# A change to a kernel

A Trainium2 kernel in Tile. Each change is traced through the code before it is run; then its result is given, and at the end why.

## The inputs

From the reference program:

~~~python
D_MODEL = 2048
BATCH = 1
SEQ = 256
DEPTH = 2
DEC_BATCH = 8
DEC_SEQ = 4
PAST_LEN = 2048
PAGE_SIZE = 128
N_MIXERS = 2
N_CONV_LAYERS = (DEPTH + 1) // 2
N_SSM_LAYERS = DEPTH // 2
N_META = 16
D_CONV = D_MODEL
CONV_WIDTH = 3
SSM_GROUP_WIDTH = 16
SSM_GROUPS = D_MODEL // SSM_GROUP_WIDTH
SSM_STATE = 64
D_FF = 4 * D_MODEL
NORM_EPS = 1e-6
kernel_name = "hybrid_shortconv_s5_decoder_step"
~~~

The reference program's inputs, by name, type and shape:

~~~text
x_prompt: float32 [1, 256, 2048]
x_sample: float32 [8, 4, 2048]
state_conv: float32 [1, 8, 2, 2048]
state_ssm_re: float32 [1, 8, 128, 64]
state_ssm_im: float32 [1, 8, 128, 64]
meta_tokens: float32 [16, 2048]
norm_mixer: float32 [2, 2048]
norm_mlp: float32 [2, 2048]
norm_final: float32 [2048]
conv_w_in: float32 [1, 2048, 6144]
conv_w: float32 [1, 3, 2048]
conv_w_out: float32 [1, 2048, 2048]
ssm_lambda_re: float32 [1, 128, 64]
ssm_lambda_im: float32 [1, 128, 64]
ssm_log_step: float32 [1, 128]
ssm_b_re: float32 [1, 128, 64, 16]
ssm_b_im: float32 [1, 128, 64, 16]
ssm_c_re: float32 [1, 128, 16, 64]
ssm_c_im: float32 [1, 128, 16, 64]
ssm_d: float32 [1, 2048]
ssm_glu_w_a: float32 [1, 2048, 2048]
ssm_glu_w_b: float32 [1, 2048, 2048]
mlp_w_up: float32 [2, 2048, 8192]
mlp_w_down: float32 [2, 8192, 2048]
~~~

## The kernel

This version passes the check below. Parts that the changes do not touch are left out, as marked.

~~~python
import math
from contextlib import ExitStack
import concourse.bass as bass
import concourse.tile as tile
from concourse import mybir
from concourse.masks import make_identity
F32 = mybir.dt.float32
F32R = mybir.dt.float32r
I32 = mybir.dt.int32
AF = mybir.ActivationFunctionType
ALU = mybir.AluOpType
PSUM = bass.MemoryType.PSUM
DRAM = bass.MemoryType.DRAM
P = 128
D = 2048
DFF = 8192
NT = D // P
NK = 76
NP = 68
NS = 8
NM = 4
NL = NK - NM
N0 = 4 * NK
N1 = 4 * NL
EPS = 1e-6
LOOK = 2
NRAW = 4
PARTS = (6, 10)
NPHASE1 = 4
class WeightStream:
    def __init__(self, nc, pool, slots):
        self.nc, self.pool, self.slots = nc, pool, slots
        self.raw, self.split = {}, {}
        self.idx = 0
        self.ndma = 0
        self.nprep = 0
    def dma_to(self, n):
        while self.ndma < min(n, len(self.slots)):
            r = self.pool.tile([P, 2, 512], F32, tag="raw", name="raw", bufs=NRAW)
            self.nc.sync.dma_start(out=r, in_=self.slots[self.ndma][0])
            self.raw[self.ndma] = r
            self.ndma += 1
    def prep_to(self, n):
        while self.nprep < min(n, len(self.slots)):
            i = self.nprep
            self.dma_to(i + 1)
            r = self.raw.pop(i)
            hi = self.pool.tile([P, 2, 512], F32R, tag="whi", name="whi", bufs=3)
            lo = self.pool.tile([P, 2, 512], F32R, tag="wlo", name="wlo", bufs=3)
            self.nc.scalar.activation(out=hi, in_=r, func=AF.Copy)
            eng = self.nc.gpsimd if self.slots[i][1] == "pool" else self.nc.vector
            eng.tensor_tensor(out=lo, in0=r, in1=hi.bitcast(F32), op=ALU.subtract)
            self.split[i] = (hi, lo)
            self.nprep += 1
    def take(self):
        i = self.idx
        self.prep_to(i + LOOK + 1)
        self.dma_to(i + LOOK + 1 + NRAW)
        self.idx += 1
        return self.split.pop(i)
def build(ctx, tc, I, O, dbg=None):
    nc = tc.nc
    V, S, G, T = nc.vector, nc.scalar, nc.gpsimd, nc.tensor
    cp = ctx.enter_context(tc.tile_pool(name="cp", bufs=1))
    wp = ctx.enter_context(tc.tile_pool(name="wp", bufs=1))
    rp = ctx.enter_context(tc.tile_pool(name="rp", bufs=1))
    tp = ctx.enter_context(tc.tile_pool(name="tp", bufs=2))
    pp = ctx.enter_context(tc.tile_pool(name="pp", bufs=1, space=PSUM))
    dp = ctx.enter_context(tc.tile_pool(name="dp", bufs=1, space=DRAM))
    ctx.enter_context(tc.manual_schedule())
    def psum():
        return pp.tile([P, 512], F32, tag="ps", name="ps", bufs=7)
    def psum1():
        return pp.tile([P, 512], F32, tag="px", name="px", bufs=1)
    slots = []
    def wslot(w, k0, c0, eng="dve"):
        slots.append((w[k0 * P:(k0 + 2) * P, c0:c0 + 512].rearrange("(t p) c -> p t c", p=P), eng))
    def wgroup(w, kts, c0, eng="dve"):
        for k0 in range(kts[0], kts[-1] + 1, 2):
            wslot(w, k0, c0, eng)
    KALL = list(range(NT))
    K1 = list(range(PARTS[0]))
    K2 = list(range(PARTS[0], NT))
    def wmlp(l):
        up, down = I["mlp_w_up"][l], I["mlp_w_down"][l]
        for f in range(9):
            if f < 8:
                for mg in range(2):
                    wgroup(up, KALL, f * 1024 + mg * 512)
            if f > 0:
                for mg in range(4):
                    wgroup(down, list(range((f - 1) * 8, f * 8)), mg * 512)
# ... lines 93 to 107 left out
    W = WeightStream(nc, wp, slots)
    tasks = []
    bg = []
    heavy = [True]
    def later(fn, delay=1, front=False):
        if front:
            i = 0
            while i < len(tasks) and tasks[i][2]:
                i += 1
            tasks.insert(i, (W.idx + delay, fn, True))
        else:
            tasks.append((W.idx + delay, fn, False))
    pend = []
    def run_pend():
        p = pend[:]
        pend.clear()
        for f in reversed(p):
            f()
    def pop_tasks(n):
        run_pend()
        if tasks and tasks[0][2] and tasks[0][0] <= W.idx:
            tasks.pop(0)[1]()
            if heavy[0]:
                return
        k = 0
        i = 0
        while i < len(tasks) and k < n:
            if not tasks[i][2] and tasks[i][0] <= W.idx:
                tasks.pop(i)[1]()
                k += 1
            else:
                i += 1
    def flush():
        while tasks or pend:
            run_pend()
            if tasks:
                tasks.pop(0)[1]()
    def group(kts, rhs, n, rate=1, fast=False):
        ps = [psum() for _ in range(4)]
        def mm(m, kk, si, hi, lo):
            xh, xl = rhs(kts[si + kk])
            o = ps[m][:, :n]
            wh, wl = hi[:, kk, m * P:(m + 1) * P], lo[:, kk, m * P:(m + 1) * P]
            T.matmul(out=o, lhsT=wh, rhs=xh, start=si == 0 and kk == 0, stop=False)
            T.matmul(out=o, lhsT=wh, rhs=xl, start=False, stop=False)
            T.matmul(out=o, lhsT=wl, rhs=xh, start=False, stop=si + 2 >= len(kts) and kk == 1)
        for si in range(0, len(kts), 2):
            while si == 0 and len(tasks) > 3 and tasks[3][2]:
                tasks.pop(0)[1]()
            hi, lo = W.take()
            if si + 2 >= len(kts):
                order = [(m, kk) for m in range(4) for kk in range(2)]
            else:
                order = [(m, kk) for kk in range(2) for m in range(4 if si else 3)]
                if si == 0:
                    order += [(3, 0), (3, 1)]
            for m, kk in order[:4]:
                mm(m, kk, si, hi, lo)
            pop_tasks(rate)
            for m, kk in order[4:]:
                mm(m, kk, si, hi, lo)
            if len(tasks) > 5 or fast:
                pop_tasks(rate)
            else:
                run_pend()
            if bg:
                f = bg.pop(0)
                if f is not None:
                    f()
        return ps
    ident = cp.tile([P, P], F32, name="ident")
    ones = cp.tile([P, P], F32, name="ones")
    pv = cp.tile([P, P], F32, name="pv")
    a4 = cp.tile([P, 4, 64], F32, name="a4")
    h = cp.tile([P, NT, N0], F32, name="h")
    acc = cp.tile([P, N0], F32, name="acc")
    rstd = cp.tile([P, N0], F32, name="rstd")
    rstd2 = cp.tile([P, N0], F32, name="rstd2")
    one1 = cp.tile([P, 1], F32, name="one1")
    MIX, MLP, FIN, CONV = 0, 32, 64, 80
    def pcol(base, t):
        return pv[:, base + t:base + t + 1]
    V.memset(one1, 1.0)
    V.memset(ones, 1.0)
    make_identity(nc, ident)
    wc = tp.tile([P, 1], F32, tag="warm", name="wc")
    S.activation(out=wc, in_=one1, func=AF.Sqrt)
    xin = rp.tile([P, 2 * 8 * N0], F32, tag="HID", name="xin", bufs=2)
    xin2 = rp.tile([P, 2 * 8 * N0], F32, tag="HID", name="xin2", bufs=2)
    xc = [xin[:, 0:4096].rearrange("p (j c) -> p j c", j=4), xin2[:, 0:4096].rearrange("p (j c) -> p j c", j=4)]
    big = rp.tile([P, 12000], F32, tag="BIG", name="big")
    vyr = rp.tile([P, 2112], F32, tag="VYR", name="vyr")
    past = big[:, 6400:6656].rearrange("p (t r) -> p t r", t=NT)
    ncv = big[:, 6656:6944].rearrange("p (t r) -> p t r", t=NT)
    meta = I["meta_tokens"].rearrange("(k j) d -> k j d", j=4)
    xpr = I["x_prompt"][0].rearrange("(k j) d -> k j d", j=4)
    xsm = I["x_sample"]
    prow = xin[:, 4096:4096 + P]
    prow2 = xin[:, 4096 + P:4096 + 2 * P]
    def load_xp(c, n):
        nc.sync.dma_start(out=xc[c // 1024][NM:NP, :, c % 1024:c % 1024 + n], in_=xpr[:, :, c:c + n])
    load_xp(0, 256)
    nc.sync.dma_start(out=prow[0:32], in_=I["norm_mixer"].rearrange("l (t p) -> (l t) p", p=P))
    W.dma_to(1)
    load_xp(256, 256)
    load_xp(512, 512)
    W.dma_to(2)
    load_xp(1024, 512)
    W.dma_to(3)
    load_xp(1536, 512)
    W.dma_to(NRAW)
    for hf in range(2):
        G.dma_start(out=xc[hf][0:NM], in_=meta[:, :, hf * 1024:hf * 1024 + 1024])
        G.dma_start(out=xc[hf][NP:NK], in_=xsm[:, :, hf * 1024:hf * 1024 + 1024])
    G.dma_start(out=prow2[0:32], in_=I["norm_mlp"].rearrange("l (t p) -> (l t) p", p=P))
    G.dma_start(out=prow2[32:48], in_=I["norm_final"].rearrange("(t p) -> t p", p=P))
    G.dma_start(out=prow2[48:96], in_=I["conv_w"][0].rearrange("w (t p) -> (w t) p", p=P))
    scv = big[:16, 4096:4096 + D]
    for b in range(2):
        G.dma_start(out=scv[b * NS:(b + 1) * NS, :], in_=I["state_conv"][0][:, b, :])
    def cols(ap, n):
        v = ap.rearrange("p (j k) -> p j k", j=4)
        return v[:, :, v.shape[2] - n // 4:]
    def square_acc(t, n, eng=None):
        hv, av = cols(h[:, t, :], n), cols(acc[:, :n], n)
        if t == 0:
            S.activation(out=av, in_=hv, func=AF.Square)
            return
        sq = tp.tile([P, N0], F32, tag="sq", name="sq")
        S.activation(out=cols(sq[:, :n], n), in_=hv, func=AF.Square)
        pend.append(lambda: (eng or V).tensor_tensor(out=acc[:, :n], in0=acc[:, :n], in1=sq[:, :n], op=ALU.add))
    def norm_tile(x, t, n, base, eng=None):
        square_acc(t, n, eng)
        hv = cols(h[:, t, :], n)
        xh, xl = cols(x[:, 0, t, :n], n), cols(x[:, 1, t, :n], n)
        g = pcol(base, t)
        S.activation(out=xh, in_=hv, func=AF.Copy, scale=g)
        pend.append(lambda: V.scalar_tensor_tensor(out=xl, in0=hv, scalar=g, in1=xh.bitcast(F32),
                                                   op0=ALU.mult, op1=ALU.subtract))
    def rsqrt_from(ps, s, y, out, then=None):
        V.tensor_scalar(out=s, in0=ps, scalar1=1.0 / D, scalar2=EPS, op0=ALU.mult, op1=ALU.add)
        S.activation(out=out, in_=s, func=AF.Sqrt)
        def rest():
            V.reciprocal(out=y, in_=out)
            V.tensor_tensor(out=out, in0=y, in1=y, op=ALU.mult)
            V.scalar_tensor_tensor(out=out, in0=out, scalar=-0.5, in1=s, op0=ALU.mult, op1=ALU.mult)
            V.scalar_tensor_tensor(out=out, in0=out, scalar=1.5, in1=y, op0=ALU.add, op1=ALU.mult)
            if then is not None:
                then()
        pend.append(rest)
    def make_rstd(n, then=None):
        ps = psum1()
        T.matmul(out=ps[:, :n], lhsT=ones, rhs=acc[:, :n], start=True, stop=True)
        s = tp.tile([P, N0], F32, tag="sq", name="ns")
        y = tp.tile([P, N0], F32, tag="sq", name="ny")
        rsqrt_from(ps[:, :n], s[:, :n], y[:, :n], rstd[:, :n], then)
    xs = rp.tile([P, 2, NT, N0], F32R, tag="XS", name="xs")
    def params():
        ps = psum1()
        T.transpose(out=ps[:, :32], in_=prow[:32], identity=ident[:32, :32])
        V.tensor_copy(out=pv[:, :32], in_=ps[:, :32])
    def params2():
        ps = psum1()
        T.transpose(out=ps[:, :96], in_=prow2[:96], identity=ident[:96, :96])
        pend.append(lambda: V.tensor_copy(out=pv[:, 32:], in_=ps[:, :96]))
    def load_x(t, ps):
        for j in range(4):
            T.transpose(out=ps[:, j * NK:(j + 1) * NK],
                        in_=xc[t // 8][:NK, j, (t % 8) * P:(t % 8 + 1) * P], identity=ident[:NK, :NK])
        def copy():
            V.tensor_copy(out=h[:, t, :], in_=ps[:, :N0])
            norm_tile(xs, t, N0, MIX, G)
        pend.append(copy)
    for t in range(2):
        load_x(t, psum())
    params()
    run_pend()
    W.prep_to(1)
    for t in range(2, 6):
        load_x(t, psum())
        run_pend()
    W.prep_to(2)
    for t in range(6, 8):
        load_x(t, psum())
        run_pend()
    for t in range(8, NT):
        later(lambda t=t: load_x(t, psum1()), 1)
    later(params2, 7)
    def load_past():
        ps = psum1()
        for t in range(NT):
            T.transpose(out=ps[:, t * 16:(t + 1) * 16], in_=scv[:, t * P:(t + 1) * P], identity=ident[:16, :16])
        pend.append(lambda: V.tensor_copy(out=past, in_=ps[:, :256].rearrange("p (t r) -> p t r", t=NT)))
    def rstd_conv():
        make_rstd(N0, lambda: V.tensor_tensor(out=rstd2, in0=rstd, in1=rstd, op=ALU.mult))
    d_wk = dp.tile([2, 64, P, 64], F32, name="d_wk")
    d_c = dp.tile([2, 64, P, 16], F32, name="d_c")
    d_m1 = dp.tile([NT, 2, 64, 4, 2, 64], F32, name="d_m1")
    d_m2 = dp.tile([NT, 2, 64, 4, 2, 64], F32, name="d_m2")
    d_t = dp.tile([4, 16, P, 4, 16], F32, name="d_t")
    def prep_tasks():
        L = []
        st = {}
        LOG2E = 1.4426950408889634
        LN2H, LN2L = 0.693359375, -2.12194440e-4
        MAGIC = 12582912.0
        TWO_PI_A, TWO_PI_B = 6.28125, 1.9340515136718750e-3
        TWO_PI_C = 2 * math.pi - TWO_PI_A - TWO_PI_B
        EXPC = [1.0 / math.factorial(k) for k in range(9)]
        def nat(i, n=64):
            return st["vy"][:, i * 64:i * 64 + n]
        def t_alloc():
            st["vy"] = rp.tile([P, 2112], F32, tag="VYR", name="nat")
            st["big"] = rp.tile([P, 12000], F32, tag="BIG", name="prep")
            bg_ = st["big"]
            G.dma_start(out=nat(0), in_=I["ssm_lambda_re"][0])
            G.dma_start(out=nat(1), in_=I["ssm_lambda_im"][0])
            G.dma_start(out=nat(2, 1), in_=I["ssm_log_step"].rearrange("o g -> g o"))
            G.dma_start(out=nat(30, 16), in_=I["ssm_d"][0].rearrange("(g c) -> g c", c=16))
            G.dma_start(out=bg_[:, 0:1024], in_=I["ssm_b_re"][0].rearrange("g p c -> g (p c)"))
            G.dma_start(out=bg_[:, 1024:2048], in_=I["ssm_b_im"][0].rearrange("g p c -> g (p c)"))
        L.append(t_alloc)
        L += [None] * 3
        def vexp(x, out, ta, tb, tcc):
            V.tensor_scalar(out=ta, in0=x, scalar1=-87.0, scalar2=88.0, op0=ALU.max, op1=ALU.min)
            V.tensor_scalar(out=tb, in0=ta, scalar1=LOG2E, scalar2=MAGIC, op0=ALU.mult, op1=ALU.add)
            V.tensor_scalar(out=tb, in0=tb, scalar1=-MAGIC, scalar2=None, op0=ALU.add)
            V.scalar_tensor_tensor(out=ta, in0=tb, scalar=-LN2H, in1=ta, op0=ALU.mult, op1=ALU.add)
            V.scalar_tensor_tensor(out=ta, in0=tb, scalar=-LN2L, in1=ta, op0=ALU.mult, op1=ALU.add)
            V.tensor_scalar(out=tcc, in0=ta, scalar1=EXPC[8], scalar2=None, op0=ALU.mult)
            for k in range(7, 0, -1):
                V.scalar_tensor_tensor(out=tcc, in0=tcc, scalar=EXPC[k], in1=ta, op0=ALU.add, op1=ALU.mult)
            V.tensor_scalar(out=tcc, in0=tcc, scalar1=1.0, scalar2=None, op0=ALU.add)
            V.tensor_scalar(out=tb.bitcast(I32), in0=tb, scalar1=127.0, scalar2=8388608.0, op0=ALU.add, op1=ALU.mult)
            V.tensor_tensor(out=out, in0=tcc, in1=tb, op=ALU.mult)
        def t_exp():
            vexp(nat(2, 1), nat(3, 1), nat(4, 1), nat(5, 1), nat(6, 1))
            V.tensor_scalar(out=nat(7), in0=nat(0), scalar1=nat(3, 1), scalar2=None, op0=ALU.mult)
            vexp(nat(7), nat(24), nat(4), nat(5), nat(6))
        def t_trig():
# ... lines 348 to 354 left out
            V.tensor_scalar(out=r, in0=r, scalar1=-3.1415925, scalar2=3.1415925, op0=ALU.max, op1=ALU.min)
            S.activation(out=nat(25), in_=r, func=AF.Sin)
            V.scalar_tensor_tensor(out=n_, in0=r, scalar=-1.0, in1=r, op0=ALU.mult, op1=ALU.max)
            V.tensor_scalar(out=n_, in0=n_, scalar1=-1.0, scalar2=math.pi / 2, op0=ALU.mult, op1=ALU.add)
            S.activation(out=nat(26), in_=n_, func=AF.Sin)
        def cmul(o, a, b):
            t = nat(4)
            G.tensor_tensor(out=nat(o), in0=nat(a), in1=nat(b), op=ALU.mult)
            G.tensor_tensor(out=t, in0=nat(a + 1), in1=nat(b + 1), op=ALU.mult)
            G.tensor_tensor(out=nat(o), in0=nat(o), in1=t, op=ALU.subtract)
            G.tensor_tensor(out=nat(o + 1), in0=nat(a), in1=nat(b + 1), op=ALU.mult)
            G.tensor_tensor(out=t, in0=nat(a + 1), in1=nat(b), op=ALU.mult)
            G.tensor_tensor(out=nat(o + 1), in0=nat(o + 1), in1=t, op=ALU.add)
        def t_abar():
# ... lines 369 to 381 left out
            V.tensor_tensor(out=nat(7), in0=nr, in1=li, op=ALU.mult)
            V.tensor_tensor(out=nat(6), in0=nat(6), in1=nat(7), op=ALU.subtract)
            V.tensor_tensor(out=nat(17), in0=nat(6), in1=nat(27), op=ALU.mult)
        def t_pow():
            cmul(10, 8, 8)
            cmul(12, 10, 8)
            cmul(14, 10, 10)
            for n in range(1, 4):
                cmul(16 + 2 * n, 14 + 2 * n, 8)
        def t_a4():
            ps = psum1()
            for ri in range(2):
                T.transpose(out=ps[:64, ri * P:(ri + 1) * P], in_=nat(14 + ri), identity=ident)
            T.transpose(out=ps[:16, 256:256 + P], in_=nat(30, 16), identity=ident)
            V.tensor_copy(out=nat(28, P)[:16], in_=ps[:16, 256:256 + P])
            for g2 in range(2):
                sl = slice(g2 * 64, g2 * 64 + 64)
                re = ps[:64, 0:P].rearrange("p (q g) -> p q g", g=2)[:, :, g2]
                im = ps[:64, P:2 * P].rearrange("p (q g) -> p q g", g=2)[:, :, g2]
# ... lines 401 to 405 left out
        def t_w(ri, tau):
            bg_ = st["big"]
            b = [bg_[:, x * 1024:(x + 1) * 1024].rearrange("g (p c) -> g p c", c=16) for x in range(2)]
            tmp = bg_[:, 2048:3072].rearrange("g (p c) -> g p c", c=16)
            wb = bg_[:, 3072:7168].rearrange("g (p t c) -> g p t c", t=4, c=16)
            e = [nat(16 + 2 * tau + x).unsqueeze(2).to_broadcast([P, 64, 16]) for x in range(2)]
            o = wb[:, :, tau, :]
            G.tensor_tensor(out=o, in0=b[ri], in1=e[0], op=ALU.mult)
            G.tensor_tensor(out=tmp, in0=b[1 - ri], in1=e[1], op=ALU.mult)
            G.tensor_tensor(out=o, in0=o, in1=tmp, op=ALU.subtract if ri == 0 else ALU.add)
        def t_wm(ri, tau):
            bg_ = st["big"]
            wb = bg_[:, 3072:7168].rearrange("g (p t c) -> g p t c", t=4, c=16)
            mb = bg_[:, 7168:11264].rearrange("g (j c p) -> g j c p", j=4, c=16)
            S.activation(out=mb[:, 3 - tau], in_=wb[:, :, tau, :].rearrange("g p c -> g c p"), func=AF.Copy)
        def t_wout(ri):
            bg_ = st["big"]
            G.dma_start(out=d_wk[ri].rearrange("p g x -> g p x"),
                        in_=bg_[:, 3072:7168].rearrange("g (p x) -> g p x", p=64))
        def t_m1out(ri, a):
            for g in (2 * a, 2 * a + 1):
                G.dma_start(out=d_m1[:, g % 2, :, g // 2, ri, :],
                            in_=st["big"][g::8, 7168:11264].rearrange("t (x p) -> t x p", p=64))
        for ri in range(2):
            for tau in range(4):
                L.append(lambda ri=ri, tau=tau: t_w(ri, tau))
                L += [None, None]
            L += [None]
            for tau in range(4):
                L.append(lambda ri=ri, tau=tau: t_wm(ri, tau))
            L += [None, lambda ri=ri: t_wout(ri)]
            L += [lambda ri=ri, a=a: t_m1out(ri, a) for a in range(4)]
            L += [None] * 6
        def t_cload():
            bg_ = st["big"] = rp.tile([P, 12000], F32, tag="BIG", name="prep2")
            G.dma_start(out=bg_[:, 0:1024], in_=I["ssm_c_re"][0].rearrange("g c p -> g (c p)"))
            G.dma_start(out=bg_[:, 1024:2048], in_=I["ssm_c_im"][0].rearrange("g c p -> g (c p)"))
        def t_cneg():
            bg_ = st["big"]
            G.tensor_scalar(out=bg_[:, 1024:2048], in0=bg_[:, 1024:2048], scalar1=-1.0, scalar2=None, op0=ALU.mult)
        L.extend([t_cload, None, None, None, t_cneg])
        def cbuf(ri, hf):
            off = 4096 + ((ri * 2 + hf) % 2) * 2560
            return st["big"][:, off:off + 2560].rearrange("g (p i c) -> g p i c", p=32, i=5)
        def t_m2(ri, hf, i):
            bg_ = st["big"]
            ps_ = slice(hf * 32, hf * 32 + 32)
            c = [bg_[:, x * 1024:(x + 1) * 1024].rearrange("g (c p) -> g p c", c=16)[:, ps_, :] for x in range(2)]
            o = cbuf(ri, hf)[:, :, i, :]
            if i == 0:
                G.tensor_copy(out=o, in_=c[ri])
                return
            tmp = bg_[:, 2048:2560].rearrange("g (p c) -> g p c", c=16)
            a = [nat(8 + 2 * (i - 1) + x)[:, ps_].unsqueeze(2).to_broadcast([P, 32, 16]) for x in range(2)]
            G.tensor_tensor(out=o, in0=c[ri], in1=a[0], op=ALU.mult)
            G.tensor_tensor(out=tmp, in0=c[1 - ri], in1=a[1], op=ALU.mult)
            G.tensor_tensor(out=o, in0=o, in1=tmp, op=ALU.add if ri == 0 else ALU.subtract)
        def t_m2out(ri, hf, a):
            cb = cbuf(ri, hf)
            ps_ = slice(hf * 32, hf * 32 + 32)
            if a == 0:
                G.dma_start(out=d_c[ri].rearrange("p g x -> g p x")[:, ps_, :], in_=cb[:, :, 0, :])
            for g in (2 * a, 2 * a + 1):
                G.dma_start(out=d_m2[:, g % 2, ps_, g // 2, ri, :],
                            in_=cb[g::8, :, 1:5, :].rearrange("t p i c -> t p (i c)"))
        for ri in range(2):
            for hf in range(2):
                for i in range(5):
                    L.append(lambda ri=ri, hf=hf, i=i: t_m2(ri, hf, i))
                    L.append(None)
                for a in range(4):
                    L.append(lambda ri=ri, hf=hf, a=a: t_m2out(ri, hf, a))
        L += [None] * 4
        def t_kalloc():
            st["big"] = rp.tile([P, 12000], F32, tag="BIG", name="prep3")
            G.memset(st["big"][:, 7168:11264], 0.0)
            G.dma_start(out=d_t.rearrange("j c (a g) i e -> (j c a) (g i e)", a=2), in_=st["big"][:, 7168:11264])
        def kld(c):
            off = (c % 2) * 2560
            b = st["big"]
            return (b[:, off:off + 2048].rearrange("r (g x) -> r g x", g=32),
                    b[:, off + 2048:off + 2560].rearrange("r (g x) -> r g x", g=32))
        def t_kload(c):
            wl, cl = kld(c)
            gs = slice(c * 32, c * 32 + 32)
            G.dma_start(out=wl, in_=d_wk.rearrange("r p g x -> (r p) g x")[:, gs, :])
            G.dma_start(out=cl, in_=d_c.rearrange("r p g x -> (r p) g x")[:, gs, :])
        def ks():
            return st["big"][:64, 5120:7168].rearrange("r (g e) -> r g e", e=16)
        def t_kmm(c, part):
            wl, cl = kld(c)
            if part == 0:
                st["kps"] = psum1()
            ps = st["kps"]
            for g in range(part * 8, part * 8 + 8):
                T.matmul(out=ps[:64, g * 16:(g + 1) * 16], lhsT=wl[:, g, :], rhs=cl[:, g, :], start=True, stop=True)
            if part == 3:
                S.activation(out=ks()[:, c * 32:(c + 1) * 32, :], in_=ps[:64, :512].rearrange("r (g e) -> r g e", e=16),
                             func=AF.Copy)
        def t_d():
            tmp = st["big"][:16, 0:2048].rearrange("r (g e) -> r g e", e=16)
            G.tensor_tensor(out=tmp, in0=ident[:16, :16].unsqueeze(1).to_broadcast([16, P, 16]),
                            in1=nat(28, P)[:16].unsqueeze(2).to_broadcast([16, P, 16]), op=ALU.mult)
            G.tensor_tensor(out=ks()[:16], in0=ks()[:16], in1=tmp, op=ALU.add)
        def t_tout(tau, j):
            G.dma_start(out=d_t[j, :, :, j + tau, :], in_=ks()[tau * 16:(tau + 1) * 16])
        L.append(t_kalloc)
        L += [lambda: t_kload(0), lambda: t_kload(1)]
        L += [None] * 12
        for c in range(4):
            for part in range(4):
                L.append(lambda c=c, part=part: t_kmm(c, part))
            if c < 2:
                L.append(lambda c=c: t_kload(c + 2))
            L += [None] * 8
        L += [t_d, None]
        for tau in range(4):
            for j in range(4 - tau):
                L += [lambda tau=tau, j=j: t_tout(tau, j), None]
        return L
    ct = [big[:, i * 304:(i + 1) * 304] for i in range(4)]
    vx = [big[:, 1216 + i * 456:1216 + (i + 1) * 456].rearrange("p (b k) -> p b k", b=6) for i in range(4)]
    z = [None, None]
    def rhs_of(x):
        return lambda kt: (x[:, 0, kt, :], x[:, 1, kt, :])
    def rhs_hid(b):
        return lambda kt: (b[kt // 8][:, 0, kt % 8, :], b[kt // 8][:, 1, kt % 8, :])
    def split(src, dh, dl):
        S.activation(out=dh, in_=src, func=AF.Copy)
        pend.append(lambda: V.tensor_tensor(out=dl, in0=src, in1=dh.bitcast(F32), op=ALU.subtract))
    def ev_c(i, ps):
        V.tensor_tensor(out=ct[i], in0=ps[:, :N0], in1=rstd2, op=ALU.mult)
    def ev_h(t, i, ps):
        v = vx[i]
        V.tensor_tensor(out=v[:, 2:6, :].rearrange("p b k -> p (b k)"), in0=ps[:, :N0], in1=ct[i], op=ALU.mult)
        G.tensor_copy(out=v[:, 0:2, 1:NP], in_=v[:, 4:6, 0:NP - 1])
        G.memset(v[:, 0:2, 0:1], 0.0)
        G.tensor_copy(out=v[:, 0:2, NP:NK], in_=past[:, t, :].rearrange("p (b s) -> p b s", b=2))
        G.tensor_copy(out=ncv[:, t, :].rearrange("p (b k) -> p b k", b=2), in_=v[:, 4:6, NP - 1:NK])
    def ev_b(t, i, ps):
        v = vx[i].rearrange("p b k -> p (b k)")
        c1 = tp.tile([P, N0], F32, tag="ea", name="c1")
        S.activation(out=c1, in_=v[:, 0:N0], func=AF.Copy, scale=pcol(CONV, t))
        b = tp.tile([P, N0], F32, tag="eb", name="b")
        V.tensor_tensor(out=b, in0=ps[:, :N0], in1=rstd, op=ALU.mult)
        V.scalar_tensor_tensor(out=c1, in0=v[:, NK:NK + N0], scalar=pcol(CONV + 16, t), in1=c1,
                               op0=ALU.mult, op1=ALU.add)
        V.scalar_tensor_tensor(out=c1, in0=v[:, 2 * NK:2 * NK + N0], scalar=pcol(CONV + 32, t), in1=c1,
                               op0=ALU.mult, op1=ALU.add)
        V.tensor_tensor(out=c1, in0=b, in1=c1, op=ALU.mult)
        zt = z[t // 8]
        split(c1, zt[:, 0, t % 8, :], zt[:, 1, t % 8, :])
    for mg in range(4):
        for part in range(3):
            if mg == 0 and part == 0:
                later(rstd_conv, 7)
            ps = group(KALL, rhs_of(xs), N0, fast=mg == 0 and part == 0)
            if mg % 2 == 0 and part == 2:
                z[mg // 2] = rp.tile([P, 2, 8, N0], F32R, tag="HID", name="z", bufs=2)
            for i in range(4):
                t = mg * 4 + i
                if part == 0:
                    later(lambda i=i, p=ps[i]: ev_c(i, p), front=True)
                    if mg == 0 and i == 3:
                        later(load_past)
                elif part == 1:
                    later(lambda t=t, i=i, p=ps[i]: ev_h(t, i, p), front=True)
                else:
                    later(lambda t=t, i=i, p=ps[i]: ev_b(t, i, p), front=True)
    def h_add(t, ps, n):
        hv = cols(h[:, t, :], n)
        V.tensor_tensor(out=hv, in0=hv, in1=cols(ps[:, :n], n), op=ALU.add)
    cvt = [None]
    def conv_state_out(c):
        if c == 0:
            cvt[0] = rp.tile([P, 2112], F32, tag="VYR", name="cvt")
        cv = cvt[0]
        ps = psum1()
        for t in range(4):
            T.transpose(out=ps[:18, t * P:(t + 1) * P], in_=ncv[:, c * 4 + t, :], identity=ident)
        def ev():
            S.activation(out=cv[:18, c * 512:(c + 1) * 512], in_=ps[:18, :512], func=AF.Copy)
            if c == 3:
                for b in range(2):
                    G.dma_start(out=O[2][0, 0, b:b + 1, :], in_=cv[b * 9:b * 9 + 1, :D])
                    G.dma_start(out=O[5][0, :, b, :], in_=cv[b * 9 + 1:b * 9 + 9, :D])
        pend.append(ev)
    xs_mlp = rp.tile([P, 2, NT, N0], F32R, tag="XS", name="xs_m0")
    def ev_out(x, t, ps, n, base):
        h_add(t, ps, n)
        norm_tile(x, t, n, base)
    for mg in range(4):
        ps = group(KALL, rhs_hid(z), N0)
        for i in range(4):
            later(lambda t=mg * 4 + i, p=ps[i]: ev_out(xs_mlp, t, p, N0, MLP), front=True)
        if mg == 0:
            for c in range(4):
                later(lambda c=c: conv_state_out(c))
        if mg == 2:
            bg.extend(prep_tasks())
    if dbg and dbg.get("stage") == 1:
        flush()
        nc.sync.dma_start(out=dbg["h"], in_=h)
        return
    def ev_up(hb, i, ps, n):
        zt = tp.tile([P, N0], F32, tag="ea", name="zt")
        V.tensor_tensor(out=zt[:, :n], in0=ps[:, :n], in1=rstd[:, :n], op=ALU.mult)
        at = tp.tile([P, N0], F32, tag="eb", name="at")
        V.scalar_tensor_tensor(out=at[:, :n], in0=zt[:, :n], scalar=0.0, in1=zt[:, :n], op0=ALU.max, op1=ALU.mult)
        split(at[:, :n], hb[:, 0, i, :n], hb[:, 1, i, :n])
    def mlp(x, n, base, last_ev):
        later(lambda: make_rstd(n), 5)
        hb = [None] * 8
        for f in range(9):
            if f < 8:
                hb[f] = rp.tile([P, 2, 8, N0], F32R, tag="HID", name="hid", bufs=2)
                for mg in range(2):
                    ps = group(KALL, lambda kt: (x()[:, 0, kt, :n], x()[:, 1, kt, :n]), n)
                    for i in range(4):
                        later(lambda b=hb[f], k=mg * 4 + i, p=ps[i]: ev_up(b, k, p, n), front=True)
            if f > 0:
                b = hb[f - 1]
                for mg in range(4):
                    ps = group(range(8), lambda kt: (b[:, 0, kt, :n], b[:, 1, kt, :n]), n)
                    for i in range(4):
                        t = mg * 4 + i
                        later(lambda t=t, p=ps[i]: h_add(t, p, n), front=True)
                    if f == 8:
                        for i in range(4):
# ... lines 635 to 637 left out
    SPLIT = 12
    def ssm_alloc():
        xr = ssm["xr"] = rp.tile([P, 2 * NT * N0], F32, tag="XS", name="ssm_xr")
        ssm["U"] = xr[:, 0:64 * NK].rearrange("p (q k) -> p q k", q=64)
        vy = rp.tile([P, 2112], F32, tag="VYR", name="vy")
        ssm["vy"] = [vy[:NK, i * 512:(i + 1) * 512] for i in range(4)]
        ssm["nvy"] = 0
        b = rp.tile([P, 12000], F32, tag="BIG", name="ssm_big")
# ... lines 646 to 666 left out
        tb = rp.tile([P, 2 * 8 * N0], F32, tag="HID", name="ssm_tb", bufs=2)
# ... lines 668 to 676 left out
    def ssm_h0(ri):
        ps = psum1()
        for a in range(4):
            T.transpose(out=ps[:, a * P:(a + 1) * P], in_=ssm["h0"][:, ri, a, :], identity=ident)
        pv_ = ps[:, :512].rearrange("p (s q) -> p s q", s=NS)
        for pi in range(2):
            q0 = 0 if pi == 0 else PARTS[0] * 4
            V.tensor_copy(out=ssm["SH"][pi][:, NP:NK, ri, :], in_=pv_[:, :, q0:q0 + PARTS[pi] * 4])
    def vy_next():
        v = ssm["vy"][ssm["nvy"] % 4]
        ssm["nvy"] += 1
        return v
    def st_a(t, psum=psum):
        x1 = tp.tile([P, N0], F32, tag="ea", name="x1")
        if t < SPLIT:
            S.activation(out=x1, in_=h[:, t, :], func=AF.Copy, scale=pcol(MIX + 16, t))
        else:
            G.tensor_scalar(out=x1, in0=h[:, t, :], scalar1=pcol(MIX + 16, t), scalar2=None, op0=ALU.mult)
        ps = psum()
        for j in range(4):
            T.transpose(out=ps[:NK, j * P:(j + 1) * P], in_=x1[:, j * NK:(j + 1) * NK], identity=ident)
# ... lines 698 to 701 left out
        if t % 2 and t < SPLIT:
            pend.append(lambda: V.tensor_copy(out=dst, in_=src))
        else:
            pend.append(lambda: S.activation(out=dst, in_=src, func=AF.Copy))
    def st_b(t, psum=psum):
        v = ssm.pop(("v", t))
        ps = psum()
        for q in range(4):
            T.transpose(out=ps[:, q * NK:(q + 1) * NK], in_=v[:, q * P:(q + 1) * P], identity=ident[:NK, :NK])
        dst = ssm["U"][:, t * 4:t * 4 + 4, :]
        src = ps[:, :N0].rearrange("p (q k) -> p q k", q=4)
        if t % 2:
            pend.append(lambda: S.activation(out=dst, in_=src, func=AF.Copy))
        else:
            pend.append(lambda: V.tensor_copy(out=dst, in_=src))
    HALF = (slice(0, 64), slice(64, 128))
    def load_m1(t):
        for g2, g in enumerate(HALF):
            nc.sync.dma_start(out=ssm["m1"][t % 5][g, :, g], in_=d_m1[t, g2].rearrange("x q r p -> x (q r) p"))
    def load_m2(t):
        for g2, g in enumerate(HALF):
            nc.sync.dma_start(out=ssm["m2"][t % 2][g, :, g], in_=d_m2[t, g2].rearrange("x q r p -> x (q r) p"))
    def load_t(t):
        for g2, g in enumerate(HALF):
            nc.sync.dma_start(out=ssm["tt"][t % 6][g, :, g],
                              in_=d_t.rearrange("j c g i e -> (j c) g (i e)")[:, t * 8 + g2:t * 8 + 8:2, :])
    def part_of(t):
        return (0, t) if t < PARTS[0] else (1, t - PARTS[0])
    def st_m1(t):
        m = ssm["m1"][t % 5]
        pi, tl = part_of(t)
        sh = ssm["SH"][pi]
        for qq in range(2):
            ps = psum()
            for n in range(4):
                T.matmul(out=ps[:, n * NK:(n + 1) * NK], lhsT=m[:, qq * 4 + n, :],
                         rhs=ssm["U"][:, t * 4 + qq * 2 + n // 2, :], start=True, stop=True)
            pr = ps[:, :N0].rearrange("p (q r k) -> p q r k", q=2, r=2)
            q0 = tl * 4 + qq * 2
            d1 = sh[:, 1:NP, :, q0:q0 + 2].rearrange("p s r q -> p q r s")
            d2 = sh[:, NK:85, :, q0:q0 + 2].rearrange("p s r q -> p q r s")
            if pi == 0 and qq == 1:
                V.tensor_copy(out=d1, in_=pr[:, :, :, 0:NP - 1])
                V.tensor_copy(out=d2, in_=pr[:, :, :, NP - 1:NK])
            else:
                S.activation(out=d1, in_=pr[:, :, :, 0:NP - 1], func=AF.Copy)
                S.activation(out=d2, in_=pr[:, :, :, NP - 1:NK], func=AF.Copy)
        if t + 5 < NT:
            load_m1(t + 5)
    def powers(n):
        pr, pi_ = ssm["pw"]
        t1 = ssm["st"][0][:, 0:64]
        for o, x, y, op in ((pr, pr, pi_, ALU.subtract), (pi_, pi_, pr, ALU.add)):
            G.tensor_tensor(out=o[:, n, :], in0=x[:, n - 1, :], in1=pr[:, 0, :], op=ALU.mult)
            G.tensor_tensor(out=t1, in0=y[:, n - 1, :], in1=pi_[:, 0, :], op=ALU.mult)
            G.tensor_tensor(out=o[:, n, :], in0=o[:, n, :], in1=t1, op=op)
    def qrange(pi):
        q0 = 0 if pi == 0 else PARTS[0] * 4
        return q0, PARTS[pi] * 4
    NBK, LBK = 4, 17
    def st_scan(pi):
        sh = ssm["SH"][pi]
        q0, nq = qrange(pi)
        bv = sh[:, 0:NP].rearrange("p (b s) r q -> p b s r q", b=NBK)
        cnt = [0]
        def tmp(nb):
            i = cnt[0] % 6
            cnt[0] += 1
            return tmp2[:, i * 320:i * 320 + nb * 2 * nq].rearrange("p (b r q) -> p b r q", b=nb, r=2)
        def coef(k, nb):
            return a4[:, 2 * k:2 * k + 2, q0:q0 + nq].unsqueeze(1).to_broadcast([P, nb, 2, nq])
        def step(items):
            us = []
            for prev, dst, nb in items:
                u, tr = tmp(nb), tmp(nb)
                V.tensor_tensor(out=u, in0=coef(1, nb), in1=prev[:, :, ::-1, :], op=ALU.mult)
                V.tensor_tensor(out=tr, in0=coef(0, nb), in1=prev, op=ALU.mult)
                us.append((u, tr, dst))
            for u, tr, dst in us:
                V.tensor_tensor(out=dst, in0=dst, in1=u, op=ALU.add)
            for u, tr, dst in us:
                V.tensor_tensor(out=dst, in0=dst, in1=tr, op=ALU.add)
# ... lines 784 to 787 left out
        def carry(c, dst):
            t = tmp2[:, 1280:1280 + 4 * nq].rearrange("p (a q) -> p a q", a=4)
            e, f = pr[:, LBK - 1], pi_[:, LBK - 1]
            V.tensor_tensor(out=t[:, 0], in0=f, in1=c[:, 1], op=ALU.mult)
            V.tensor_tensor(out=t[:, 1], in0=f, in1=c[:, 0], op=ALU.mult)
            V.tensor_tensor(out=t[:, 2], in0=e, in1=c[:, 0], op=ALU.mult)
            V.tensor_tensor(out=t[:, 3], in0=e, in1=c[:, 1], op=ALU.mult)
            V.tensor_tensor(out=dst[:, 0], in0=dst[:, 0], in1=t[:, 0], op=ALU.subtract)
            V.tensor_tensor(out=dst[:, 1], in0=dst[:, 1], in1=t[:, 1], op=ALU.add)
            V.tensor_tensor(out=dst, in0=dst, in1=t[:, 2:4], op=ALU.add)
# ... lines 798 to 804 left out
        for b in range(1, NBK):
# ... lines 806 to 812 left out
            V.tensor_tensor(out=hi_, in0=hi_, in1=t3, op=ALU.add)
            V.tensor_tensor(out=hr, in0=hr, in1=t2, op=ALU.subtract)
            V.tensor_tensor(out=hi_, in0=hi_, in1=t1, op=ALU.add)
    def st_scan_samples(pi):
        sh = ssm["SH"][pi]
        q0, nq = qrange(pi)
        x, y = (s_[:, 0:NS * nq].rearrange("p (s q) -> p s q", s=NS) for s_ in ssm["st"])
        dst, src = sh[:, NK + 1:NK + 1 + NS], sh[:, NP:NK]
        ar, ai = (a4[:, k, q0:q0 + nq].unsqueeze(1).to_broadcast([P, NS, nq]) for k in (0, 3))
        for ri in range(2):
            d = dst[:, :, ri]
            G.tensor_tensor(out=x, in0=ar, in1=src[:, :, ri], op=ALU.mult)
            G.tensor_tensor(out=y, in0=ai, in1=src[:, :, 1 - ri], op=ALU.mult)
            G.tensor_tensor(out=x, in0=x, in1=y, op=ALU.subtract if ri == 0 else ALU.add)
            G.tensor_tensor(out=d, in0=d, in1=x, op=ALU.add)
    def st_t(t):
        ps = ssm[("y", t)] = psum()
        for ql in range(4):
            T.matmul(out=ps[:NK, ql * P:(ql + 1) * P], lhsT=ssm["U"][:, t * 4 + ql, :], rhs=ssm["tt"][t % 6][:, ql, :],
                     start=ql == 0, stop=False)
        if t + 6 < NT:
            load_t(t + 6)
    def st_y(t):
        pi, tl = part_of(t)
        ps = ssm.pop(("y", t))
        for n in range(8):
            T.matmul(out=ps[:NK, n // 2 * P:(n // 2 + 1) * P], lhsT=ssm["SH"][pi][:, 0:NK, n % 2, tl * 4 + n // 2],
                     rhs=ssm["m2"][t % 2][:, n, :], start=False, stop=n == 7)
        if t + 2 < NT:
            load_m2(t + 2)
        y = ssm[("yt", t)] = vy_next()
        S.activation(out=y.rearrange("k (i g c) -> k g i c", i=4, g=8),
                     in_=ps[:NK, :512].rearrange("k (g i c) -> k g i c", g=8, i=4), func=AF.Copy)
    def g_at(t):
        p0 = PARTS[0]
        if t < p0:
            return gh[0][:, t, :], gh[0][:, p0 + t, :]
        n = NT - 2 * p0
        hi = gh[1][:, t - p0, :]
        return hi, (gh[0][:, p0 + t, :] if t < p0 + n else gh[1][:, t, :])
    def st_c(t):
        y = ssm.pop(("yt", t)).rearrange("k (i x) -> k i x", i=4)
        ps = psum()
        for i in range(4):
            T.transpose(out=ps[:, i * NK:(i + 1) * NK], in_=y[:, i, :],
                        identity=ident[:NK, :NK])
        gt = tp.tile([P, N0], F32, tag="eb", name="gt")
        S.activation(out=gt[:, :N1].rearrange("p (i k) -> p i k", i=4),
                     in_=ps[:, :N0].rearrange("p (i k) -> p i k", i=4)[:, :, NM:], func=AF.Gelu_apprx_tanh)
        gt_hi, gt_lo = g_at(t)
        S.activation(out=gt_hi, in_=gt[:, :N1], func=AF.Copy)
        G.tensor_tensor(out=gt_lo, in0=gt[:, :N1], in1=gt_hi.bitcast(F32), op=ALU.subtract)
    def warm_sqrt():
        w = tp.tile([P, 1], F32, tag="warm", name="warm")
        S.activation(out=w, in_=one1, func=AF.Sqrt)
    alloc_done = [False]
    def ssm_pre(t):
        def sa():
            if not alloc_done[0]:
                ssm_alloc()
                later(lambda: ssm_h0(0), 3)
                later(lambda: ssm_h0(1), 4)
                for n in range(1, LBK):
                    powers(n)
                alloc_done[0] = True
            square_acc(t, N0)
            if t < SPLIT:
                st_a(t, psum1)
            if t == 11:
                warm_sqrt()
        if t < SPLIT:
            later(sa, 1)
            later(lambda: st_b(t, psum1), 2)
        else:
            later(sa, 1)
    heavy[0] = False
    mlp(lambda: xs_mlp, N0, MLP, ssm_pre)
    assert not bg
    flush()
    if dbg and dbg.get("stage") == 2:
        nc.sync.dma_start(out=dbg["h"], in_=h)
        return
    for t in range(SPLIT, NT):
        st_a(t)
        if t == SPLIT + 1:
            run_pend()
    ps = psum()
    accv = acc.rearrange("p (j k) -> p j k", j=4)
    for j in range(4):
        T.matmul(out=ps[:, :NK], lhsT=ssm["sel"][:, j, :], rhs=accv[:, j, :], start=j == 0, stop=j == 3)
    rT = rstd2[:, :NK]
    rsqrt_from(ps[:, :NK], rstd2[:, NK:2 * NK], rstd2[:, 2 * NK:3 * NK], rT)
    run_pend()
    for t in range(SPLIT, NT):
        st_b(t)
    run_pend()
    tmp2 = ssm["tmp"]
    gh[0] = rp.tile([P, NT, N1], F32R, tag="HID", name="g0", bufs=2)
    def scale_u(t):
        u = ssm["U"][:, t * 4:t * 4 + 4, :]
        V.tensor_tensor(out=u, in0=u, in1=rT.unsqueeze(1).to_broadcast([P, 4, NK]), op=ALU.mult)
# ... lines 914 to 930 left out
    for t in range(5):
        st_t(t)
    def y_run(ts):
        ts = list(ts)
        for n, t in enumerate(ts):
            if ("y", t) not in ssm:
                st_t(t)
            st_y(t)
            if n > 0:
                st_c(ts[n - 1])
        st_c(ts[-1])
    y_run(TP1)
    part = ssm["part"]
    fin = ssm["fin"]
    def fin_copy(pi):
        q0, nq = qrange(pi)
        G.tensor_copy(out=fin[0].rearrange("p (s r q) -> p s r q", s=9, r=2)[:, :, :, q0:q0 + nq],
                      in_=ssm["SH"][pi][:, NK:85])
    fin_copy(0)
    def rhs_g(kt):
        return g_at(kt)
    for gi in range(NPHASE1):
        ps = group(K1, rhs_g, N1, 0)
# ... lines 954 to 956 left out
    gh[1] = rp.tile([P, NT, N1], F32R, tag="HID", name="g1", bufs=2)
    y_run(TP2)
    def fin_tr(a):
        ps = psum1()
        n = 4 if a < 2 else 1
        for s in range(n):
            T.transpose(out=ps[:, s * P:(s + 1) * P], in_=fin[0][:, (a * 4 + s) * P:(a * 4 + s + 1) * P], identity=ident)
        S.activation(out=fin[1][:, a * 512:a * 512 + n * P], in_=ps[:, :n * P], func=AF.Copy)
        if a == 2:
            fv = fin[1].rearrange("r (s x) -> r s x", s=9)
            for ri in range(2):
                rows = slice(ri * 64, ri * 64 + 64)
                G.dma_start(out=O[3 + ri][0, 0].rearrange("(q g) p -> q (g p)", g=2), in_=fv[rows, 0, :])
                G.dma_start(out=O[6 + ri][0].rearrange("s (q g) p -> q s (g p)", g=2), in_=fv[rows, 1:9, :])
    fin_copy(1)
    for a in range(3):
        later(lambda a=a: fin_tr(a), 4 + a)
    xs_l1 = [None]
    held = []
    def ev_gb(mg, i, ps, pt):
        sg = ssm["sg"][(mg % 2) * 4 + i]
        src = ps[:, :N1]
        if pt is not None:
            V.tensor_tensor(out=pt, in0=pt, in1=src, op=ALU.add)
            src = pt
        S.activation(out=sg, in_=src, func=AF.Sigmoid)
    def ev_ga(mg, i, ps, pt):
        t = mg * 4 + i
        sg = ssm["sg"][(mg % 2) * 4 + i]
        src = ps[:, :N1]
        if pt is not None:
            V.tensor_tensor(out=pt, in0=pt, in1=src, op=ALU.add)
            src = pt
        V.tensor_tensor(out=sg, in0=sg, in1=src, op=ALU.mult)
        hv = cols(h[:, t, :], N1)
        V.tensor_tensor(out=hv, in0=hv, in1=cols(sg, N1), op=ALU.add)
        (held if hold[0] else tasks).append((W.idx, lambda: norm_l1(t), False))
    def norm_l1(t):
        if xs_l1[0] is None:
            xs_l1[0] = rp.tile([P, 2, NT, N0], F32R, tag="XS", name="xs_m1")
        norm_tile(xs_l1[0], t, N1, MLP + 16)
# ... lines 998 to 1002 left out
        ps = group(K2 if gi < NPHASE1 else KALL, rhs_g, N1)
# ... lines 1004 to 1010 left out
    def fin_ev(t):
        def fe():
            if "xf" not in fb:
                fb["xf"] = rp.tile([P, 2 * NT * N0], F32, tag="XS", name="xf")
                fb["out"] = rp.tile([P, 12000], F32, tag="BIG", name="yout")
            square_acc(t, N1)
            S.activation(out=cols(fb["xf"][:, t * N1:(t + 1) * N1], N1), in_=cols(h[:, t, :], N1), func=AF.Copy,
                         scale=pcol(FIN, t))
        later(fe)
# ... lines 1020 to 1026 left out
        T.matmul(out=psr[:NL, j:j + 1], lhsT=accv[:, j, :], rhs=one1, start=True, stop=True)
# ... lines 1028 to 1043 left out
        cs = slice(mg * 512, mg * 512 + 512)
        nc.sync.dma_start(out=yp[:, :, cs], in_=ov[0:64, :, cs])
        S.dma_start(out=O[1][:, :, cs], in_=ov[64:72, :, cs])
_INS = ["x_prompt", "x_sample", "state_conv", "state_ssm_re", "state_ssm_im", "meta_tokens",
# ... lines 1048 to 1050 left out
_OUTS = [(1, 256, D), (8, 4, D), (1, 1, 2, D), (1, 1, 128, 64), (1, 1, 128, 64),
         (1, 8, 2, D), (1, 8, 128, 64), (1, 8, 128, 64)]
def kernel(**inputs):
# ... lines 1054 to 1058 left out
    for n in _INS:
        a = np.ascontiguousarray(inputs[n])
        arrays[f"in_{n}"] = a
        ins[n] = nc.dram_tensor(f"in_{n}", a.shape, mybir.dt.from_np(a.dtype), kind="ExternalInput").ap()
    for i, s in enumerate(_OUTS):
        outs.append(nc.dram_tensor(f"out_{i}", s, F32, kind="ExternalOutput").ap())
# ... lines 1065 to 1069 left out
~~~

## The check

Each version is built for the chip and then run in the instruction-level simulator with its race detector on. The run must end, and the outputs must be finite and agree with the reference within bounds. A version can fail by a data race, a semaphore race, a deadlock, NaN or inf, wrong values, a read of memory that it has not written, or a refusal by the build. The simulator fills memory that was never written with NaN and refuses most reads of bytes that still belong to an earlier tile. Tile gives a tile its slot at its first write; tiles of one tag take their slots in the order in which the code first writes them, while other ready work may be reordered; a deadlock over slots is found when the kernel is built.

## Change 1, to the kernel above

~~~diff
--- before.py
+++ after.py
@@ -190,6 +190,9 @@
     V.memset(one1, 1.0)
     V.memset(ones, 1.0)
     make_identity(nc, ident)
+    wps = psum1()
+    for _ in range(4):
+        T.matmul(out=wps[:, :P], lhsT=ones, rhs=ones, start=True, stop=True)
     wc = tp.tile([P, 1], F32, tag="warm", name="wc")
     S.activation(out=wc, in_=one1, func=AF.Sqrt)
     xin = rp.tile([P, 2 * 8 * N0], F32, tag="HID", name="xin", bufs=2)
@@ -207,6 +210,8 @@
     def load_xp(c, n):
         nc.sync.dma_start(out=xc[c // 1024][NM:NP, :, c % 1024:c % 1024 + n], in_=xpr[:, :, c:c + n])
     load_xp(0, 256)
+    S.dma_start(out=xc[0][0:NM, :, 0:256], in_=meta[:, :, 0:256])
+    S.dma_start(out=xc[0][NP:NK, :, 0:256], in_=xsm[:, :, 0:256])
     nc.sync.dma_start(out=prow[0:32], in_=I["norm_mixer"].rearrange("l (t p) -> (l t) p", p=P))
     W.dma_to(1)
     load_xp(256, 256)
@@ -217,8 +222,10 @@
     load_xp(1536, 512)
     W.dma_to(NRAW)
     for hf in range(2):
-        G.dma_start(out=xc[hf][0:NM], in_=meta[:, :, hf * 1024:hf * 1024 + 1024])
-        G.dma_start(out=xc[hf][NP:NK], in_=xsm[:, :, hf * 1024:hf * 1024 + 1024])
+        c0 = 256 if hf == 0 else 0
+        cs = slice(hf * 1024 + c0, hf * 1024 + 1024)
+        G.dma_start(out=xc[hf][0:NM, :, c0:], in_=meta[:, :, cs])
+        G.dma_start(out=xc[hf][NP:NK, :, c0:], in_=xsm[:, :, cs])
     G.dma_start(out=prow2[0:32], in_=I["norm_mlp"].rearrange("l (t p) -> (l t) p", p=P))
     G.dma_start(out=prow2[32:48], in_=I["norm_final"].rearrange("(t p) -> t p", p=P))
     G.dma_start(out=prow2[48:96], in_=I["conv_w"][0].rearrange("w (t p) -> (w t) p", p=P))
@@ -236,14 +243,15 @@
         sq = tp.tile([P, N0], F32, tag="sq", name="sq")
         S.activation(out=cols(sq[:, :n], n), in_=hv, func=AF.Square)
         pend.append(lambda: (eng or V).tensor_tensor(out=acc[:, :n], in0=acc[:, :n], in1=sq[:, :n], op=ALU.add))
+    def scale_hi(x, t, n, base):
+        S.activation(out=cols(x[:, 0, t, :n], n), in_=cols(h[:, t, :], n), func=AF.Copy, scale=pcol(base, t))
+    def scale_lo(x, t, n, base):
+        V.scalar_tensor_tensor(out=cols(x[:, 1, t, :n], n), in0=cols(h[:, t, :], n), scalar=pcol(base, t),
+                               in1=cols(x[:, 0, t, :n], n).bitcast(F32), op0=ALU.mult, op1=ALU.subtract)
     def norm_tile(x, t, n, base, eng=None):
         square_acc(t, n, eng)
-        hv = cols(h[:, t, :], n)
-        xh, xl = cols(x[:, 0, t, :n], n), cols(x[:, 1, t, :n], n)
-        g = pcol(base, t)
-        S.activation(out=xh, in_=hv, func=AF.Copy, scale=g)
-        pend.append(lambda: V.scalar_tensor_tensor(out=xl, in0=hv, scalar=g, in1=xh.bitcast(F32),
-                                                   op0=ALU.mult, op1=ALU.subtract))
+        scale_hi(x, t, n, base)
+        pend.append(lambda: scale_lo(x, t, n, base))
     def rsqrt_from(ps, s, y, out, then=None):
         V.tensor_scalar(out=s, in0=ps, scalar1=1.0 / D, scalar2=EPS, op0=ALU.mult, op1=ALU.add)
         S.activation(out=out, in_=s, func=AF.Sqrt)
@@ -274,25 +282,39 @@
         for j in range(4):
             T.transpose(out=ps[:, j * NK:(j + 1) * NK],
                         in_=xc[t // 8][:NK, j, (t % 8) * P:(t % 8 + 1) * P], identity=ident[:NK, :NK])
-        def copy():
-            V.tensor_copy(out=h[:, t, :], in_=ps[:, :N0])
-            norm_tile(xs, t, N0, MIX, G)
-        pend.append(copy)
-    for t in range(2):
-        load_x(t, psum())
+        return ps
+    def load_cp(t, ps):
+        V.tensor_copy(out=h[:, t, :], in_=ps[:, :N0])
+        scale_hi(xs, t, N0, MIX)
+    def load_tile(t):
+        ps = load_x(t, psum1())
+        def cp():
+            load_cp(t, ps)
+            square_acc(t, N0, G)
+            pend.append(lambda: scale_lo(xs, t, N0, MIX))
+        pend.append(cp)
+    p8 = [load_x(0, psum())]
     params()
-    run_pend()
-    W.prep_to(1)
-    for t in range(2, 6):
-        load_x(t, psum())
-        run_pend()
+    load_cp(0, p8[0])
+    for t in range(1, 4):
+        p8.append(load_x(t, psum()))
+        load_cp(t, p8[t])
+        if t == 1:
+            W.prep_to(1)
+        scale_lo(xs, t - 1, N0, MIX)
+    scale_lo(xs, 3, N0, MIX)
     W.prep_to(2)
-    for t in range(6, 8):
-        load_x(t, psum())
-        run_pend()
+    for t in range(4, 8):
+        p8.append(load_x(t, psum()))
     for t in range(8, NT):
-        later(lambda t=t: load_x(t, psum1()), 1)
-    later(params2, 7)
+        later(lambda t=t: load_tile(t))
+        if t % 2 == 0:
+            later(lambda t=t: (load_cp(t - 4, p8[t - 4]), load_cp(t - 3, p8[t - 3]),
+                               pend.append(lambda: (scale_lo(xs, t - 4, N0, MIX), scale_lo(xs, t - 3, N0, MIX))))
+                  if t < 12 else None)
+    for t in range(0, 8, 2):
+        later(lambda t=t: (square_acc(t, N0, G), square_acc(t + 1, N0, G)))
+    later(params2)
     def load_past():
         ps = psum1()
         for t in range(NT):
~~~

### Trace

1. The diff, hunk by hunk.
- Hunk 1: `wps = psum1()` (tag "px", one bank) and four F32 matmuls of `ones` into 128 columns.
- Hunk 2: two scalar-queue DMAs into `xc[0][0:NM, :, 0:256]` and `xc[0][NP:NK, :, 0:256]`.
- Hunk 3: the gpsimd loads of `xc` start at column 256 for half 0 and at 0 for half 1.
- Hunk 4: `norm_tile` is split into `scale_hi` and `scale_lo`, on `h`, `xs` and `pv`.
- Hunk 5: `load_x` only transposes. Copies go to `load_cp` and squares to separate `square_acc` calls. Tiles 0 to 3 are copied at once, tiles 4 to 7 stay in PSUM (tag "ps", 7 buffers), and tiles 8 to 15 use `load_tile` through `later`. Four square tasks for tiles 0 to 7 follow, then `params2`.

2. Warm-up matmuls. `ones` is written by `V.memset(ones, 1.0)` above them. The shapes are 128x128 by 128x128 into 128 fp32 columns, inside one bank, each with `start=True`. `make_rstd` already uses `ones` as an F32 stationary operand. Nothing reads `wps`, and the next "px" tile is first written in `params`, on the same engine. The Trainium skill's "TensorE: Matmul & The Clock Gate" says matmuls start and complete in program order, so the reuse by a transpose is ordered. Closed.

3. Does the DMA split cover every row and column of `xc`? Half 0, rows 0:4 and 76-8=68:76: columns 0:256 come from the scalar queue and 256:1024 from gpsimd, with source slice 256:1024. Half 1: `c0=0`, source slice 1024:2048. Rows 4:68 come from `load_xp` with 256+256+512 and 512+512. The destination shapes [4,4,768] and [8,4,768] match their sources. The pieces are disjoint and complete. `xin` and `xin2` are two buffers of tag "HID", as before.

4. `scale_hi` and `scale_lo`. Both use the same access patterns and scalar as the old `norm_tile`. `scale_lo` reads `x[:, 0]`, written by `scale_hi` of the same tile. In the prologue the order is `load_x(0)`, `params()`, then `load_cp(0, p8[0])`. `params` writes `pv[:, :32]` directly, before `pcol(MIX, 0)` is read. For t=1, 2, 3 the loop runs `load_cp(t)` and then `scale_lo(t-1)`, and `scale_lo(xs, 3, ...)` finishes. Tiles 0 to 3 of `xs` are complete.

5. PSUM slots. `p8[0..6]` take 7 slots and `p8[7]` takes the slot of `p8[0]`, already read by `load_cp(0)`. At the start of the first group `p8[4..7]` are live and 3 slots are free. At si=0 the order is (0,0),(1,0),(2,0),(0,1), then a pop, then (1,1),(2,1),(3,0),(3,1). The fourth group tile is first written at (3,0) and needs the slot of `p8[4]`, whose read by `load_cp(4)` comes in the code only at the second pop. Is there a cycle? The vector work ahead of that copy is `load_cp(8)`, which needs the transposes of tile 8. Those were issued in the first pop, ahead of (3,0) on TensorE. Nothing leading to `load_cp(4)` needs (3,0), so the vector engine can free the slot while TensorE waits. No dependency cycle stands in the printed lines, provided ready work may go ahead of the stalled write. How `manual_schedule` treats this is not printed, so some risk of a deadlock remains.

6. Task queue at the first group. In list order, all due at `W.idx` 1: load 8, copy 4/5, load 9, load 10, copy 6/7, load 11, load 12, None, load 13, load 14, None, load 15, sq(0,1), sq(2,3), sq(4,5), sq(6,7), `params2`; then `rstd_conv`, due at 7. `fast=True` and `rate=1` give two pops per weight slot, and each pop first runs `pend`.

7. Is `xs` written in time? Weight slot s reads tiles 2s and 2s+1.
- Slot 0: the first pop runs load 8. The second runs `cp` of tile 8, then copy 4/5.
- Slot 1: the first pop runs `pend` in reverse: `scale_lo` of 4 and 5, `scale_lo` of 8, then the accumulator add of 8. It then pops load 9. The second pops load 10.
- Slot 2 reads tiles 4 and 5, which are written. Its pops run copy 6/7 and load 11, and the second pop's `pend` does `scale_lo` of 6 and 7.
- Slot 3 reads tiles 6 and 7, written. Its pops run load 12 and None.
- Slot 4 pops load 13 and load 14; slot 5 pops None and load 15.
- Slot 6: the first pop copies tile 15 and the second runs its `scale_lo`. Slot 7 reads 14 and 15, written.
The `xs` order holds for all 16 tiles.

8. Who writes `acc` first? `square_acc` initialises it only for `t == 0`: `S.activation(out=av, in_=hv, func=AF.Square)`. Every other tile adds with `in0=acc[:, :n]`. Before the change tile 0 went through `norm_tile` first. Now `load_cp(xs, 0)` has no square, and the only call with t=0 is in the sq(0,1) task. That is entry 12 of the queue counted from 0, popped in slot 6's first pop.

9. A correction to step 8: the prologue call is `load_cp(0, p8[0])`, and it indeed does only the copy and `scale_hi`.

10. Could an earlier write of `acc` exist? It is `cp.tile([P, N0], F32, name="acc")`, with no memset after it. The left-out lines 93 to 107 precede its creation, and nothing is left out between its creation and this group. In slot 0's second pop, `cp` of tile 8 calls `square_acc(8, N0, G)`, which pends `G.tensor_tensor(out=acc, in0=acc, in1=sq)`. It is issued in slot 1's first pop, with `acc` never written. Tiles 9 to 14 follow likewise.

11. What follows later? In slot 6 the Square of tile 0 overwrites all 304 columns of `acc`, discarding the adds of tiles 8 to 14. Next come the adds of tiles 1 and 15, then 2 to 7. The write/read dependencies keep this code order. `make_rstd` would see the squares of only 9 tiles out of 16, so `rstd` would be finite but too large. That fault comes after the unwritten read.

12. `rstd_conv` is popped after the squares: sq(6,7) goes in slot 7's second pop, and its pending adds run at the next `pop_tasks`, before any further task. `params2` comes next and fills `pv[:, 32:]` before `CONV` is used. Neither adds an earlier fault.

13. Weighing. The DMA split, the `xs` order and the warm-up matmuls hold. The deferred initialisation of `acc` is certain on every schedule: the gpsimd add of tile 8 reads SBUF that no instruction has written. NaN on the way and the lost squares follow from the same line. The slot pressure of step 5 is only possible. The forecast is a failure by a read of never-written memory.

Verdict before the run: it reads memory that it has not written, or goes out of bounds (chance of passing: 3 in 100).

### Result

The version read memory that it had not written, or went out of bounds.

~~~text
RuntimeError: Attempt to read data for sbuf tensor acc_79 (id: 11) accessed memory that's uninitialized
~~~

## Trying a fix

Step 10 found it: `acc_79` is `acc`, first read by tile 8's add. Tile 0 must initialise it in the prologue. Likewise `rstd_conv` follows 17 tasks, but group 0 pops only 16, leaving `rstd2` unwritten for `ev_c`; it must be popped fifteenth, so `rest` runs.

~~~diff
--- before.py
+++ after.py
@@ -297,4 +297,5 @@
     params()
     load_cp(0, p8[0])
+    square_acc(0, N0, G)
     for t in range(1, 4):
         p8.append(load_x(t, psum()))
@@ -309,11 +310,9 @@
     for t in range(8, NT):
         later(lambda t=t: load_tile(t))
-        if t % 2 == 0:
+        if t in (8, 10):
             later(lambda t=t: (load_cp(t - 4, p8[t - 4]), load_cp(t - 3, p8[t - 3]),
-                               pend.append(lambda: (scale_lo(xs, t - 4, N0, MIX), scale_lo(xs, t - 3, N0, MIX))))
-                  if t < 12 else None)
+                               pend.append(lambda: (scale_lo(xs, t - 4, N0, MIX), scale_lo(xs, t - 3, N0, MIX)))))
     for t in range(0, 8, 2):
-        later(lambda t=t: (square_acc(t, N0, G), square_acc(t + 1, N0, G)))
-    later(params2)
+        later(lambda t=t: (square_acc(t, N0, G) if t else None, square_acc(t + 1, N0, G)))
     def load_past():
         ps = psum1()
@@ -582,4 +581,5 @@
             if mg == 0 and part == 0:
                 later(rstd_conv, 7)
+                later(params2)
             ps = group(KALL, rhs_of(xs), N0, fast=mg == 0 and part == 0)
             if mg % 2 == 0 and part == 2:
~~~

Tile 0's Square now precedes every add, and its task no longer overwrites `acc`. Eight loads, two copies and four square tasks leave `rstd_conv` fifteenth, after all adds; the sixteenth pop runs `rest` and issues `params2`, ahead of `CONV`'s first use. At most two `sq` tiles stay live, matching `bufs=2`. The failing version got past the build, which speaks for the PSUM slots, yet changed order could still expose a slot deadlock. Chance of passing: 86 in 100.

The patched version passed the check.

The run confirms that the two mends together pass; neither was tested alone, and a chip was not tried. The patch cures both faults and gives up the delay of tile 0's square. "Tile 0 must initialise it in the prologue" is false: a zero fill would do if no Square overwrote later sums. "it must be popped fifteenth" is false as a rule: the fifteenth pop is the latest that serves. Due at 7, the thirteenth or fourteenth would also serve, if fewer tasks stood ahead and the squares still came first.

## Why change 1 failed

`square_acc` starts the sum only in `if t == 0`, so tile 0's call has to come before every other tile's add. Before the change `norm_tile` issued tile 0's Square in the prologue, ahead of every pended add. The rule that unwritten SBUF may as a rule not be read comes from the check. Zeroing `acc` alone would only quiet it: the late Square of tile 0 would still overwrite the adds of tiles 8 to 14.

The second rule is that `ev_c` may run only after `rest` has written `rstd2`. The direct `tasks.pop(0)[1]()` in `group` tests no due number and calls no `run_pend`. Before the change eight loads and `params2` stood ahead of `rstd_conv`, which left time for both. No run showed this second fault by itself.

By the code a chip would be harmed: seven tiles' squares are lost, and `ev_c` multiplies by stale `rstd2`.

The trace in hindsight. The forecast was right. Steps 8 and 10 decided it; step 11's count of 9 surviving tiles holds. Step 8: "the only call with t=0" is false: `ssm_pre` and `ev_out` also reach tile 0, though later. Its "tile 0 went through `norm_tile` first" is false too: `run_pend` runs `reversed(p)`, so tile 1 went first, but its add was pended and issued after tile 0's Square. Its "load_cp(xs, 0)" was corrected in step 9. Step 10: "nothing is left out between its creation and this group" is false: three gaps lie inside `prep_tasks`, whose bodies run later. Step 12: "before any further task" is false: `tasks.pop(0)[1]()` in `group` runs `ev_c` for tile 0 without `run_pend`, before `rstd_conv`, so the unwritten read of `rstd2` was missed. Its "`params2` comes next" is false for the same reason: the `ev_c` tasks stand in front of it. Step 5's deadlock doubt is settled for the build, since the simulator ran. The patched version keeps the squares of all 16 tiles.

To carry over. When accumulation calls move into a delayed queue, find which call initialises the accumulator and its position in pop order. Then count pops per slot up to the first consumer, including direct pops that bypass the due check.
